# A change to a kernel

A Trainium2 kernel in raw Bass. Each change is traced through the code before it is run; then its result is given, and at the end why.

## The inputs

From the reference program:

~~~python
D_MODEL = 1024
BATCH = 1
SEQ = 512
DEPTH = 1
MEM_LEN = 256
HEAD_DIM = 64
ATTN_WIDTH = D_MODEL // 2
N_Q_HEADS = ATTN_WIDTH // HEAD_DIM
N_KV_HEADS = N_Q_HEADS // 4
Q_PER_KV = N_Q_HEADS // N_KV_HEADS
WINDOW = 128
BLOCK = 128
CONV_CH = D_MODEL // 4
CONV_WIDTH = 31
MEM_WIDTH = D_MODEL // 4
N_MEM_HEADS = MEM_WIDTH // HEAD_DIM
MIX_WIDTH = ATTN_WIDTH + CONV_CH + MEM_WIDTH
ROPE_THETA = 500000.0
ROPE_DIM = HEAD_DIM // 4
D_FF = 256 * math.ceil(8 * D_MODEL / 3 / 256)
EPS = 1e-6
Q_COLS = N_Q_HEADS * HEAD_DIM
KV_COLS = N_KV_HEADS * HEAD_DIM
GLU_COLS = 2 * CONV_CH
MQ_COLS = N_MEM_HEADS * HEAD_DIM
IN_COLS = Q_COLS + 2 * KV_COLS + GLU_COLS + MQ_COLS
SPLITS = [Q_COLS, Q_COLS + KV_COLS, Q_COLS + 2 * KV_COLS, Q_COLS + 2 * KV_COLS + GLU_COLS]
DEPTH_2 = 2
N_MIXERS = 2
N_HEADS = 16
N_KV_HEADS_2 = 4
GROUP = N_HEADS // N_KV_HEADS_2
IDX_HEADS = 8
IDX_DIM = 64
TOPK_MAX = 256
Q_BLOCK = 128
ROPE_THETA_2 = 10000.0
CONV_WIDTH_2 = 3
NORM_EPS = 1e-6
def setup_inputs(seed=0):
    out = dict(first_inputs(seed))
    for name, value in second_inputs(seed + 1).items():
        if name != "x":
            out[name + "_2"] = value
    return out
def setup_inputs(seed=0):
    import zlib
    import numpy as np
    out = dict(_drawn_inputs(seed))
    spreads = {}
    factors = {'g_q': 7.972,
     'g_k': 7.877,
     'sinks': 64.0,
     'b_dw': 3.859,
     'g_conv_ln': 2.918,
     'b_conv_ln': 8.0,
     'g_mem': 8.0,
     'g_mq': 8.0,
     'g_mk': 8.0,
     'norm1_g_2': 4.602,
     'norm2_g_2': 7.299,
     'attn_q_norm_g_2': 8.0,
     'attn_k_norm_g_2': 8.0,
     'idx_k_ln_g_2': 8.0,
     'idx_k_ln_b_2': 8.0}
    for name, (base, spread) in spreads.items():
        noise = np.random.default_rng([zlib.crc32(name.encode()), seed]).standard_normal(out[name].shape)
        drawn = base * np.exp(spread * noise) if base else spread * noise
        out[name] = __import__('jax').numpy.asarray(drawn.astype(out[name].dtype))
    for name, factor in factors.items():
        out[name] = (out[name] * factor).astype(out[name].dtype)
    return out
~~~

## The kernel

This version passes the check below. Parts that the changes do not touch are left out, as marked.

~~~python
from contextlib import ExitStack
import math
import numpy as np
import concourse.bass as bass
from concourse import mybir
ALU = mybir.AluOpType
ACT = mybir.ActivationFunctionType
F32 = mybir.dt.float32
F32R = mybir.dt.float32r
BF16 = mybir.dt.bfloat16
I32 = mybir.dt.int32
AX_X = mybir.AxisListType.X
P = 128
T = 512
D = 1024
KC = D // P
FF = 2816
FC = FF // P
M = 256
TT = T // P
MT = M // P
HD = 64
HV = HD + 1
RING = 4
LEAD = 3
WT = KC * P
DOWN_CUTS = (0, 6, 12, 17, 22)
UP_JOBS = 2 * FC
DOWN_JOBS = 4 * KC
ADA = 512
ADA_STEPS = 2 * 6 * D // ADA
ADA_PER_FFN = 8
# ... lines 33 to 62 left out
        self.sem, self.keys, self.given = sem, list(keys), 0
# ... lines 64 to 69 left out
def build(nc, A, out):
    ctx = ExitStack()
    with ctx:
        def sem(name):
            return ctx.enter_context(nc.semaphore(name))
        def keep(name, cols, dt=F32):
            return ctx.enter_context(nc.sbuf_tensor(name, [P, cols], dt))
        x = keep("x", KC * T)
        h_hi = keep("h_hi", KC * T, F32R)
        h_lo = keep("h_lo", KC * T, F32R)
        w_raw = keep("w_raw", RING * WT)
        w_hi = keep("w_hi", RING * WT, F32R)
        w_lo = keep("w_lo", RING * WT, F32R)
        tmp = keep("tmp", 4 * T)
        ssum = keep("ssum", T)
        ada_raw = keep("ada_raw", 2 * 2 * ADA)
        ada_sum = keep("ada_sum", ADA)
        ps = ctx.enter_context(nc.psum_tensor("ps", [P, 8 * T], F32))
        def stage_memory(wanted):
            with ExitStack() as s:
                return [s.enter_context(nc.sbuf_tensor(n, [P, c], dt)) for n, c, dt in wanted]
        hid_hi, hid_lo = stage_memory([("hid_hi", FC * T, F32R), ("hid_lo", FC * T, F32R)])
# ... lines 92 to 99 left out
        _, outA_lo, outA_hi = stage_memory([("under_outA", 4 * P, F32), ("outA_lo", KC * T, F32R), ("outA_hi", KC * T, F32R)])
        (matsB, _, qB, kB, vB, qi, ki, _, dmask, score, relu, pB, pTB, qnB, hsB, hrB, ropB, kraw,
         ident16B, mask16B, qscB, qnsB, osbB) = \
            stage_memory([
# ... lines 104 to 106 left out
                ("pTB", 4 * T, F32), ("qnB", 2 * T, F32), ("hsB", 2 * T, F32), ("hrB", T, F32), ("ropB", 2 * T, F32),
                ("kraw", T, F32), ("ident16B", P, BF16), ("mask16B", 2 * P, BF16), ("qscB", 64, F32), ("qnsB", 64, F32),
# ... lines 109 to 114 stand in the diff
        keep("stage_room", 2 * FC * T)
        ones = keep("ones", P)
        cols = keep("cols", NCOLS)
        modc = keep("modc", 2 * 6 * KC)
# ... lines 119 to 126 left out
        small = keep("small", 4 * 12)
        top8 = keep("top8", 8)
        shifted = keep("shifted", 8)
        qstd = keep("qstd", 8 * 8)
# ... lines 131 to 136 stand in the diff
        tab_one, tab_two, tab_sin, tab_cos = (ada_raw[:, n * T:(n + 1) * T] for n in range(4))
        def bank(n):
            return ps[:, n * T:(n + 1) * T]
        def chunk(t, k, width=T):
            return t[:, k * width:(k + 1) * width]
# ... lines 142 to 144 left out
        def f32(ap):
            return ap.bitcast(F32)
# ... lines 147 to 151 left out
        TILES_A = ["g0", "a0", "kA", "g1", "a1", "vA", "qA0", "qA1", "qA2", "qA3", "mq0", "mq1",
                   "mk0", "mk1", "mv0", "mv1"]
        TILES_B = ["ki", "wi", "qi0", "qi1", "qi2", "qi3", "vB0", "vB1", "kB0", "kB1"] + [f"qB{t}" for t in range(8)]
        first_job, at = {}, 0
# ... lines 156 to 167 left out
        w_in = [sem(f"w_in{s}") for s in range(RING)]
        w_hi_done = sem("w_hi_done")
        w_lo_done = sem("w_lo_done")
        job_done = sem("job_done")
        silu_done = sem("silu_done")
        hid_done = sem("hid_done")
        hid_hi_done = sem("hid_hi_done")
        hid_lo_done = sem("hid_lo_done")
# ... lines 176 to 207 left out
        out_done = sem("out_done")
# ... lines 209 to 214 stand in the diff
        SPREAD_AT = {n: (0, 2) if n else (1, 0) for n in RAW}
        SHIFTED = range(3, 7)
        def ada_from(n):
            return 2 if n == 0 else 1
# ... lines 219 to 304 left out
        PAIRS = PAIRS_A + PAIRS_B
# ... lines 306 to 408 left out
        def after(eng, marks, key):
            eng.wait_ge(marks.sem, marks.value[key])
# ... lines 411 to 416 stand in the diff
            def load(first, i, step, src):
                slot, width = first % RING, src.shape[-1]
                sp.wait_ge(w_lo_done, i * step + (first + 1))
                sp.dma_start(w_raw[:, slot * WT:slot * WT + width], src).then_inc(w_in[slot], 16)
# ... lines 421 to 424 left out
            def ffn(n):
                J = first_job[f"ffn{n}"]
                if n:
                    for s in range(4):
                        up_tile(n, 0, s)
# ... lines 430 to 436 stand in the diff
                             .rearrange("a p n -> (a p) n"))
            def project(stage, count):
                J = first_job[stage]
                with sp.Fori(0, count // 4) as i:
                    for s in range(4):
                        load(J + s, i, 4, tile_of(WEIGHTS[stage], i * 4 + s))
            sp.dma_start(cols[:, :], A["cols"]).then_inc(consts_in, 16)
# ... lines 444 to 451 left out
            def swap_halves(t):
# ... lines 453 to 464 left out
                half = 8 if t in TILES_A else HD // 2
# ... lines 466 to 494 left out
        def _(pool):
# ... lines 496 to 518 left out
            def split(first):
                slot = first % RING
                pool.wait_ge(w_hi_done, first + 1)
                pool.wait_ge(w_lo_done, first + RING)
                for half in range(2):
                    at = slot * WT + half * WT // 2
                    low = pool.tensor_tensor(w_lo[:, at:at + WT // 2], w_raw[:, at:at + WT // 2],
                                             f32(w_hi[:, at:at + WT // 2]), ALU.subtract)
                low.then_inc(w_lo_done, 1)
# ... lines 528 to 608 left out
        def _(pe):
# ... lines 610 to 622 left out
            def moving(k, lo=0, width=T):
                return h_hi[:, k * T + lo:k * T + lo + width], h_lo[:, k * T + lo:k * T + lo + width]
# ... lines 625 to 640 left out
            def first_two(js, n, pairs=1):
# ... lines 642 to 649 left out
                for pair in range(pairs):
                    last = pair == pairs - 1
# ... lines 652 to 666 left out
            def ffn(n):
                J = first_job[f"ffn{n}"]
                N = 2 * n
                def up(i, first=False, normed_first=None):
                    if first:
                        first_two(J, N, RAW_PAIRS.get(N, 1))
                    if normed_first == 0:
                        pe.wait_ge(hid_done, i * 2 + (n * FC + 1))
                        take(J + 1, i)
                        for k in range(KC):
                            pe.wait_ge(h_lo_done, N * KC + k + 1)
                            for s in range(2):
                                mm = product(None, bank(s), [(weights(J + s, k), moving(k))], k == 0, k == KC - 1)
                                if k == KC - 1:
                                    mm.then_inc(job_done, 1)
                    for s in range(2 * RAW_PAIRS.get(N, 1) if first else 2 if normed_first == 0 else 0, 4):
                        if s % 2 == 0:
                            pe.wait_ge(hid_done, i * 2 + (n * FC + s // 2 + 1))
                        take(J + s, i)
# ... lines 686 to 695 stand in the diff
                        take(js, i, 8)
                        c0, c1 = DOWN_CUTS[part], DOWN_CUTS[part + 1]
                        product(None, bank(4 + tile),
                                [(weights(js, c - c0), (chunk(hid_hi, c), chunk(hid_lo, c))) for c in range(c0, c1)],
                                part == 0, part == 3).then_inc(job_done, 1)
# ... lines 701 to 709 stand in the diff
                with pe.Fori(0, KC // 4) as i:
                    for s in range(4):
# ... lines 712 to 747 left out
            def tile_job(tiles, stage, m, n_norm, between):
# ... lines 749 to 752 left out
                dest = tile_bank(t)
# ... lines 754 to 1066 left out
        def _(act):
            def split(first, i, step):
                slot = first % RING
                act.wait_ge(w_in[slot], i * (16 * step // RING) + 16 * (first // RING + 1))
                act.wait_ge(job_done, i * step + (first + 1))
                act.activation(chunk(w_hi, slot, WT), chunk(w_raw, slot, WT), ACT.Copy).then_inc(w_hi_done, 1)
            def lead(first, i=0, step=4):
                if first + LEAD < JOBS or step > 4:
                    split(first + LEAD, i, step)
# ... lines 1076 to 1083 left out
            def norm(n, shift):
# ... lines 1085 to 1093 left out
                if n == 0:
                    for early in range(RING, RING + 2):
                        split(RAW[n] + early, 0, 4)
                for k in range(KC):
                    act.wait_ge(normed, KC * n + k + 1)
                    if k < KC - 1:
# ... lines 1100 to 1106 stand in the diff
                        act.activation(ada_sum[:, :], ada_sum[:, :], ACT.Silu).then_inc(silu_done, 1)
            def tables(which, sign):
                after(act, g_misc, (which, "clamp"))
                act.activation(tab_sin, tab_one, ACT.Sin, scale=sign).then_inc(a_misc.at((which, "sin")), 1)
                act.activation(tab_two, tab_one, ACT.Abs).then_inc(a_misc.at((which, "abs")), 1)
                after(act, a_misc, (which, "abs"))
                act.activation(tab_cos, tab_two, ACT.Sin, bias=tiny[:, 1:2], scale=-1.0)\
                    .then_inc(a_misc.at((which, "cos")), 1)
# ... lines 1115 to 1121 stand in the diff
                                lead(J + 3, i)
                        elif not (first and s == 0):
# ... lines 1124 to 1129 stand in the diff
                            act.wait_ge(gate_scaled, n + 2 if n else u + 1)
                            if n < 2:
                                act.activation(chunk(tmp, u), chunk(tmp, u), ACT.Silu).then_inc(silu_done, 1)
                            else:
                                act.activation(chunk(tmp, u), chunk(tmp, u), ACT.Silu, bias=shift_out(2 * n, 0))\
                                    .then_inc(silu_done, 1)
                        elif s % 2 == 0:
                            act.wait_ge(job_done, i * 4 + (J + s + 1 + RING))
                            act.wait_ge(hid_done, i * 2 + (F + 1))
                            act.activation(chunk(tmp, u), bank(s), ACT.Silu).then_inc(silu_done, 1)
                        else:
# ... lines 1141 to 1156 stand in the diff
                    tables(("tabA", "tabB")[n], col(("sign_a", "sign_b")[n]))
                if n < 3:
# ... lines 1159 to 1165 stand in the diff
                J = first_job[stage]
                with act.Fori(0, KC // 4) as i:
# ... lines 1168 to 1205 left out
            def query_std(which, count):
                mine = [QUERIES[which == "B"].index(t) for t in TURNED_SQUARES if t[1] == which]
                first, last = 2 * TT * mine[0], 2 * TT * (mine[-1] + 1)
# ... lines 1209 to 1213 left out
                act.activation(qstd[:, last:count], bank(4 if which == "B" else 7)[:, last:count], ACT.Sqrt, bias=tiny[:, 0:1],
                               scale=1.0 / HD).then_inc(a_misc.at("std" + which), 1)
# ... lines 1216 to 1414 left out
        def _(dve):
            def split(first, i=0, step=4):
                slot = first % RING
                dve.wait_ge(w_hi_done, i * step + (first + 1))
                dve.tensor_tensor(chunk(w_lo, slot, WT), chunk(w_raw, slot, WT), f32(chunk(w_hi, slot, WT)),
                                  ALU.subtract).then_inc(w_lo_done, 1)
            def lead(first, i=0, step=4):
                if first + LEAD < JOBS or step > 4:
                    split(first + LEAD, i, step)
# ... lines 1424 to 1431 left out
            def update_x(r, j, b, gates, job, i, step):
                dve.wait_ge(job_done, i * step + (job + 1 + RING))
                here = x[:, bass.ds(j * T, T)]
                dve.scalar_tensor_tensor(here, bank(b), gates[:, bass.ds(j, 1)], here, ALU.mult, ALU.add)\
                    .then_inc(x_done, 1)
# ... lines 1437 to 1441 left out
            def shift_through(n, q):
                job, acc = RAW[n] + q, shift_sum(n, q)
# ... lines 1444 to 1453 left out
            def norm(n, gain, shift):
# ... lines 1455 to 1464 left out
                rstd, ring = bank(6), 3
                if n == 0:
                    ring = 2
                    dve.tensor_copy(ssum[:, :], rstd).then_inc(rstd_kept, 1)
                    dve.wait_ge(rstd_kept, 1)
                    dve.wait_ge(job_done, 2 + RING)
                    dve.tensor_tensor(ada_sum[:, :], bank(0), ssum[:, :], ALU.mult).then_inc(gate_scaled, 1)
                    dve.tensor_tensor(chunk(tmp, 2), bank(1), ssum[:, :], ALU.mult).then_inc(up_scaled, 1)
                for k in range(KC + 1):
# ... lines 1474 to 1480 stand in the diff
                        dve.wait_ge(silu_done, 1)
# ... lines 1482 to 1488 stand in the diff
                    dve.tensor_copy(ssum[:, :], rstd).then_inc(rstd_kept, 1)
                    dve.wait_ge(rstd_kept, n + 1)
                if n in SHIFTED:
                    after(dve, p_misc, f"shift{n}")
                    for s in range(2):
                        width = shift_sum(n, s).shape[-1]
# ... lines 1495 to 1500 stand in the diff
                                         col(g, 0, KC), ALU.add, ALU.mult).then_inc(d_misc.at(f"geff{n}"), 1)
            def ffn(n, gain, shift, gates, next_gain=None):
                norm(2 * n, gain, shift)
# ... lines 1504 to 1526 left out
                def ada_total(a):
                    dve.wait_ge(ada_back_in, a * 64 + 64)
                    dve.tensor_reduce(ada_four[:, :], ada_back.rearrange("p (b q) -> p q b", q=4), AX_X, ALU.add)\
                        .then_inc(ada_four_done, 1)
# ... lines 1531 to 1544 stand in the diff
                            if totals and s == 3:
                                ada_total(i + (n * ADA_PER_FFN - ada_from(n) - 1))
# ... lines 1547 to 1568 left out
                        elif s % 2:
                            dve.wait_ge(job_done, i * 4 + (J + s + 1 + RING))
                            dve.wait_ge(silu_done, i * 2 + (n * FC + u + 1))
                            dve.wait_ge(hid_lo_done, i * 2 + (n * FC + u + 1))
                            dve.tensor_tensor(chunk(tmp, 2 + u), chunk(tmp, u), bank(s), ALU.mult)\
                                .then_inc(hid_done, 1)
# ... lines 1575 to 1587 stand in the diff
                                sum_x(2 * n + 1, i * 2 + t, t)
                            if next_gain is not None:
# ... lines 1590 to 1596 stand in the diff
                    up(ada_from(n), True)
# ... lines 1598 to 1605 stand in the diff
                    gains(2 * n - 2, f"n1_{n - 1}", 6 * n - 5, 12 * n)
                    gains(2 * n - 1, f"n2_{n - 1}", 6 * n - 2, 12 * n)
# ... lines 1608 to 1614 stand in the diff
                J = first_job[stage]
                clear_sum(r)
                for i in range(KC // 4):
                    for s in range(4):
                        if stage == "outC" or i * 4 + s + LEAD >= KC:
                            if i * 4 + s + LEAD == KC:
                                dve.wait_ge(w_lo_done, J + KC + RING)
# ... lines 1622 to 1667 left out
            def pair_max(pair, qns):
                n, q = keys_of(pair), query_column(pair)
                top_, shift = small2(0, pair), small2(1, pair)
# ... lines 1671 to 1693 left out
            def keep_turned(pair, pT, width):
                X = PAIRS.index(pair)
# ... lines 1696 to 2014 left out
    for n, (gate, up, down, l) in enumerate(ffns):
# ... lines 2016 to 2053 left out
~~~

## The check

Each version is built for the chip and then run in the instruction-level simulator with its race detector on. The run must end, and the outputs must be finite and agree with the reference within bounds. A version can fail by a data race, a semaphore race, a deadlock, NaN or inf, wrong values, a read of memory that it has not written, or a refusal by the build. The simulator fills memory that was never written with NaN and refuses most reads of bytes that still belong to an earlier tile.

## Change 1, to the kernel above

~~~diff
--- before.py
+++ after.py
@@ -109,6 +109,9 @@
                 ("osbB", 4 * P, F32)])
         _, ada_turned = stage_memory([("under_turned", 42 * T, F32), ("ada_turned", ADA, F32)])
         _, raw2_hi, raw2_lo = stage_memory([("under_raw2", 28 * T, F32), ("raw2_hi", KC * T, F32R), ("raw2_lo", KC * T, F32R)])
+        _, t_hi, t_lo = stage_memory([("under_t", 6 * T, F32), ("t_hi", 8 * T, F32R), ("t_lo", 8 * T, F32R)])
+        _, hid_whole = stage_memory([("under_hid", FC * T, F32), ("hid_whole", FC * T, F32)])
+        _, t_sum, h_whole = stage_memory([("under_sums", (FC + 10) * T, F32), ("t_sum", 4 * T, F32), ("h_whole", KC * T, F32)])
         zc, _, c_sb, tap, y_hi, y_lo = stage_memory([
             ("zc", 2 * (PAD_B + T), F32), ("roomC", 508, F32), ("c_sb", 2 * T, F32), ("tap", 2 * T, F32), ("y_hi", KC * T, F32R),
             ("y_lo", KC * T, F32R)])
@@ -131,6 +134,7 @@
         qinv = keep("qinv", 8 * 8)
         wi = keep("wi", TT * 8)
         spare = keep("spare", 1)
+        shift_gap = keep("shift_gap", KC // 2)
         ada_four = keep("ada_four", ADA // P)
         ada_room = nc.dram_tensor("ada_room", (P, 4 * TT), F32).ap()
         ada_part, ada_back = wi[:, 0:4 * TT], wi[:, 4 * TT:8 * TT]
@@ -209,6 +213,19 @@
         swaps_cleared = sem("swaps_cleared")
         pos_in = sem("pos_in")
         prep = sem("prep")
+        t_sum_done = sem("t_sum_done")
+        t_hi_done = sem("t_hi_done")
+        t_lo_done = sem("t_lo_done")
+        shift_gap_done = sem("shift_gap_done")
+        w_sum_done = sem("w_sum_done")
+        first_hi_done = sem("first_hi_done")
+        first_lo_done = sem("first_lo_done")
+        third_hi_done = sem("third_hi_done")
+        third_lo_done = sem("third_lo_done")
+        part_done = sem("part_done")
+        part_kept = sem("part_kept")
+        up_sum_done = sem("up_sum_done")
+        gate_sum_done = sem("gate_sum_done")
         RAW = {n: first_job[stage] for n, stage in enumerate(("ffn0", "mixA", "ffn1", "mixB", "ffn2", "mixC", "ffn3"))}
         RAW_PAIRS = {n: 2 if n == 0 else 1 for n in RAW}
         TOTAL_AT = {n: (0, 1) if n else (0, KC - 2) for n in RAW}
@@ -411,6 +428,54 @@
         def after_nth(eng, marks, n):
             if n >= 0:
                 eng.wait_ge(marks.sem, n + 1)
+        HT = T // 2
+        HW = WT // 2
+        UNIT0 = 4
+        UNITS = FC - UNIT0
+        SEVEN = (3,)
+        PART = {"A11": 1, "A12": 2, "S2": 3, "S1": 4, "S3": 5}
+        KEPT = {"A11": 1, "S2": 2, "S1": 3, "S3": 4}
+        W_SUM = {"S3": 1, "S1": 2, "S2": 3, "S4": 4}
+        def unit_job(n, u):
+            return first_job[f"ffn{n}"] + 2 * u
+        def nth_unit(n, u):
+            return UNITS * SEVEN.index(n) + u - UNIT0
+        def half_of(n, name):
+            slot = {"A11": 0, "A12": 0, "S3": 1, "S2": 2, "S4": 2, "S1": 3, "A22": 3}[name]
+            at = ((first_job[f"ffn{n}"] + slot) % RING) * WT
+            return at + (HW if name in ("A12", "S4", "A22") else 0)
+        def raw_half(n, u, which):
+            slot = (unit_job(n, u) + which // 2) % RING
+            return w_raw[:, slot * WT + (which % 2) * HW:slot * WT + (which % 2 + 1) * HW]
+        def raw_arrived(eng, n, u, i, which):
+            job = unit_job(n, u) + which
+            eng.wait_ge(w_in[job % RING], i * 16 + 16 * (job // RING + 1))
+        def unit_bank(u, what):
+            at = {"a": (0, 2), "b": (1, 3), "c": (4, 5), "e": (6, 7)}[what][u % 2]
+            return ps[:, at * T:at * T + HT]
+        def two_banks(first, second):
+            return ps.rearrange("p (h t) -> p h t", t=T)[:, first:second + 1:second - first, 0:HT]
+        def gate_banks(u):
+            return two_banks(*((1, 4), (3, 5))[u % 2])
+        def up_banks(u):
+            return two_banks(*((0, 6), (2, 7))[u % 2])
+        def gate_sum(u):
+            return chunk(tmp, u % 2)
+        def kept_part(u, name):
+            if name in ("A11", "S2"):
+                at = (u % 2) * T + (HT if name == "S2" else 0)
+            else:
+                at = 2 * T + (HT if name == "S1" else 0)
+            return tmp[:, at:at + HT]
+        def sum_room(n):
+            return ada_raw[:, 0:HW]
+        def t_place(t, k):
+            return t[:, k * WT:(k + 1) * WT]
+        def t_room(k, f=None):
+            at = (k % 2) * WT
+            return t_sum[:, at:at + WT] if f is None else t_sum[:, at + f * HT:at + (f + 1) * HT]
+        def fresh(n, k, ring):
+            return chunk(h_whole, k) if n % 2 == 0 and n // 2 in SEVEN else chunk(tmp, k % ring)
         block = ctx.enter_context(nc.Block())
         @block.sync
         def _(sp):
@@ -430,7 +495,10 @@
                 with sp.Fori(1, FC // 2) as i:
                     for s in range(4):
                         up_tile(n, i, s)
-                with sp.Fori(0, KC) as j:
+                if n in SEVEN:
+                    for s in range(8):
+                        load(J + UP_JOBS + s, 0, 4, A[f"down{n}"][s % 2, :, DOWN_CUTS[s // 2] * P:DOWN_CUTS[s // 2 + 1] * P])
+                with sp.Fori(2 if n in SEVEN else 0, KC) as j:
                     for s in range(4):
                         load(J + UP_JOBS + s, j, 4,
                              A[f"down{n}"][bass.ds(j, 1), :, DOWN_CUTS[s] * P:DOWN_CUTS[s + 1] * P]
@@ -686,10 +754,46 @@
                         ready = (lambda k: pe.wait_ge(h_lo_done, N * KC + k + 1)) if s == normed_first else None
                         product(ready, bank(s), [(weights(J + s, k), moving(k)) for k in range(KC)], True, True)\
                             .then_inc(job_done, 1)
-                def down(i):
+                def half_product(dest, name, moving_of, first, last):
+                    at = half_of(n, name)
+                    for c in range(KC // 2):
+                        cut = slice(at + c * P, at + (c + 1) * P)
+                        m_hi, m_lo = moving_of(c)
+                        pe.matmul(dest, w_hi[:, cut], m_hi, start=first and c == 0, stop=False, skip_group_check=not first)
+                        pe.matmul(dest, w_hi[:, cut], m_lo, start=False, stop=False, skip_group_check=not first)
+                        mm = pe.matmul(dest, w_lo[:, cut], m_hi, start=False, stop=c == KC // 2 - 1, skip_group_check=not first)
+                    return mm
+                def t_moving(f):
+                    return lambda k: (t_hi[:, k * WT + f * HT:k * WT + (f + 1) * HT],
+                                      t_lo[:, k * WT + f * HT:k * WT + (f + 1) * HT])
+                def h_moving(row, half):
+                    return lambda k: moving(row * (KC // 2) + k, half * HT, HT)
+                def unit(i, e):
+                    u = UNIT0 + e
+                    m, F, g = nth_unit(n, u), n * FC + u, unit_job(n, u)
+                    a, b, c = (unit_bank(u, what) for what in "abc")
+                    pe.wait_ge(hid_done, i * 2 + (F + 1))
+                    pe.wait_ge(first_lo_done, i * 2 + (m + 1))
+                    half_product(a, "A11", h_moving(0, 0), True, False).then_inc(part_done, 1)
+                    half_product(b, "A12", h_moving(1, 0), True, True).then_inc(part_done, 1)
+                    pe.wait_ge(w_lo_done, i * 4 + (g + 1 + RING))
+                    pe.wait_ge(part_kept, i * 8 + (4 * m + KEPT["A11"]))
+                    half_product(a, "S2", t_moving(1), False, False).then_inc(part_done, 1)
+                    pe.wait_ge(w_lo_done, i * 4 + (g + 2 + RING))
+                    half_product(c, "S1", t_moving(0), True, False).then_inc(part_done, 1)
+                    pe.wait_ge(third_lo_done, i * 2 + (m + 1))
+                    pe.wait_ge(part_kept, i * 8 + (4 * m + KEPT["S2"]))
+                    half_product(a, "S3", t_moving(2), False, False).then_inc(part_done, 1)
+                    pe.wait_ge(part_kept, i * 8 + (4 * m + KEPT["S1"]))
+                    half_product(c, "S4", h_moving(1, 1), False, True).then_inc(job_done, 1)
+                    pe.wait_ge(part_kept, i * 8 + (4 * m + KEPT["S3"]))
+                    half_product(a, "A22", t_moving(3), False, True).then_inc(job_done, 1)
+                def down(i, by_parts=False):
                     for s in range(8):
-                        tile, part = s // 4, s % 4
+                        tile, part = (s % 2, s // 2) if by_parts else (s // 4, s % 4)
                         js = J + UP_JOBS + s
+                        if by_parts and part == 0:
+                            pe.wait_ge(hid_done, n * FC + FC - 2 + tile + 3)
                         pe.wait_ge(hid_lo_done, n * FC + DOWN_CUTS[part + 1] + 2)
                         if part == 0:
                             pe.wait_ge(x_done, i * 2 + (8 * (2 * n + 1) + tile - 1))
@@ -701,9 +805,17 @@
                 up(0, True, 2)
                 if n == 0:
                     up(1, False, 0)
-                with pe.Fori(2 if n == 0 else 1, FC // 2) as i:
-                    up(i)
-                with pe.Fori(0, KC // 2) as i:
+                if n in SEVEN:
+                    up(1)
+                    pe.wait_ge(t_lo_done, KC // 2 * (SEVEN.index(n) + 1))
+                    with pe.Fori(0, UNITS // 2) as i:
+                        for e in range(2):
+                            unit(i, e)
+                    down(0, True)
+                else:
+                    with pe.Fori(2 if n == 0 else 1, FC // 2) as i:
+                        up(i)
+                with pe.Fori(1 if n in SEVEN else 0, KC // 2) as i:
                     down(i)
             def project(stage, r, ready_sem, ready, hi, lo):
                 J = first_job[stage]
@@ -1100,7 +1212,7 @@
                         act.wait_ge(raw_read, (KC - 1) * n + k + 1)
                     else:
                         act.wait_ge(job_done, RAW[n] + 2 * RAW_PAIRS[n] + RING)
-                    act.activation(chunk(h_hi, k), chunk(tmp, k % (2 if n == 0 else 3)), ACT.Identity, bias=shift[:, k:k + 1])\
+                    act.activation(chunk(h_hi, k), fresh(n, k, 2 if n == 0 else 3), ACT.Identity, bias=shift[:, k:k + 1])\
                         .then_inc(h_hi_done, 1)
                     if n == 0 and k == 1:
                         act.wait_ge(gate_scaled, 1)
@@ -1115,7 +1227,7 @@
             def ffn(n, shift, next_gain=None):
                 norm(2 * n, shift)
                 J = first_job[f"ffn{n}"]
-                def up(i, first=False):
+                def up(i, first=False, others=False):
                     for s in range(4):
                         if first and n == 0:
                             if s == 0:
@@ -1124,6 +1236,8 @@
                             lead(J + s, i)
                         u = s // 2
                         F = n * FC + u
+                        if others and s >= 2:
+                            t_high(s - 2)
                         if first and s == 0 and n == 0:
                             pass
                         elif first and s % 2 == 0 and u < RAW_PAIRS.get(2 * n, 0):
@@ -1141,16 +1255,117 @@
                             act.wait_ge(hid_done, i * 2 + (F + 3))
                             act.activation(hid_hi[:, bass.ds(i * (2 * T) + u * T, T)], chunk(tmp, 2 + u), ACT.Copy)\
                                 .then_inc(hid_hi_done, 1)
-                def down(i, last):
+                def hidden_high(u, i=0):
+                    act.wait_ge(hid_done, i * 2 + (n * FC + u + 3))
+                    act.activation(hid_hi[:, bass.ds(i * (2 * T) + u * T, T)],
+                                   (hid_whole if u >= UNIT0 else tmp)[:, (u if u >= UNIT0 else 2 + u % 2) * T:
+                                                                      (u + 1 if u >= UNIT0 else 3 + u % 2) * T], ACT.Copy)\
+                        .then_inc(hid_hi_done, 1)
+                def gate_silu(u):
+                    act.wait_ge(job_done, unit_job(n, u) + 1 + RING)
+                    act.wait_ge(hid_done, n * FC + u + 1)
+                    act.activation(chunk(tmp, u % 2), bank(2 * (u % 2)), ACT.Silu).then_inc(silu_done, 1)
+                def t_high(k):
+                    act.wait_ge(t_sum_done, 4 * (KC // 2 * SEVEN.index(n) + k + 1))
+                    act.activation(t_place(t_hi, k), t_room(k), ACT.Copy, scale=-1.0).then_inc(t_hi_done, 1)
+                def first_high_of(u, i, e):
+                    raw_arrived(act, n, u, i * 2, 0)
+                    if u == UNIT0 and e is None:
+                        act.wait_ge(job_done, unit_job(n, u) + 1)
+                    else:
+                        act.wait_ge(part_done, i * 10 + (5 * nth_unit(n, u - 1) + PART["A12"]))
+                    at = half_of(n, "A11")
+                    act.activation(w_hi[:, at:at + WT], w_raw[:, (unit_job(n, u) % RING) * WT:(unit_job(n, u) % RING + 1) * WT],
+                                   ACT.Copy).then_inc(first_hi_done, 1)
+                def third_high_of(u, i, e):
+                    act.wait_ge(w_sum_done, i * 8 + (4 * nth_unit(n, u) + W_SUM["S3"]))
+                    if u == UNIT0 and e is None:
+                        act.wait_ge(job_done, unit_job(n, u) + 2)
+                    else:
+                        act.wait_ge(part_done, i * 10 + (5 * nth_unit(n, u - 1) + PART["S3"]))
+                    at = half_of(n, "S3")
+                    act.activation(w_hi[:, at:at + HW], sum_room(n), ACT.Copy).then_inc(third_hi_done, 1)
+                def second_high_of(u, i, which):
+                    act.wait_ge(w_sum_done, i * 8 + (4 * nth_unit(n, u) + W_SUM[("S4", "S1")[which]]))
+                    act.wait_ge(job_done, i * 4 + (unit_job(n, u) + 1 + which if u > UNIT0 else unit_job(n, u) + 3 + which))
+                    at, slot = half_of(n, ("S2", "S1")[which]), (unit_job(n, u) + which) % RING
+                    act.activation(w_hi[:, at:at + WT], w_raw[:, slot * WT:(slot + 1) * WT], ACT.Copy).then_inc(w_hi_done, 1)
+                def keep_part(i, u, name):
+                    m = nth_unit(n, u)
+                    act.wait_ge(part_done, i * 10 + (5 * m + PART[name]))
+                    if name == "A11":
+                        act.wait_ge(hid_done, i * 2 + (n * FC + u + 1))
+                    if name == "S1":
+                        act.wait_ge(hid_done, i * 2 + (n * FC + u + 2))
+                    act.activation(kept_part(u, name), unit_bank(u, "c" if name == "S1" else "a"), ACT.Copy)\
+                        .then_inc(part_kept, 1)
+                def unit(i, e, last=False):
+                    u = UNIT0 + e
+                    v = u + 1
+                    keep_part(i, u, "A11")
+                    if last:
+                        hidden_high(UNIT0)
+                        early_down(0)
+                    else:
+                        first_high_of(v, i, e)
+                    keep_part(i, u, "S2")
+                    keep_part(i, u, "S1")
+                    keep_part(i, u, "S3")
+                    if last:
+                        early_down(1)
+                        early_down(2)
+                    else:
+                        third_high_of(v, i, e)
+                        second_high_of(v, i, 0)
+                    act.wait_ge(gate_sum_done, i * 2 + (nth_unit(n, u) + 1))
+                    act.activation(gate_sum(u), gate_sum(u), ACT.Silu).then_inc(silu_done, 1)
+                    if not last:
+                        second_high_of(v, i, 1)
+                def early_down(s):
+                    job, m = J + UP_JOBS + s, nth_unit(n, FC - 1)
+                    slot = job % RING
+                    act.wait_ge(w_in[slot], 16 * (job // RING + 1))
+                    if s < 2:
+                        act.wait_ge(part_done, 5 * m + PART[("A12", "S3")[s]])
+                    else:
+                        act.wait_ge(job_done, job + 1)
+                    act.activation(chunk(w_hi, slot, WT), chunk(w_raw, slot, WT), ACT.Copy).then_inc(w_hi_done, 1)
+                def units():
+                    up(0, True, others=True)
+                    lead(J + 4)
+                    t_high(2)
+                    gate_silu(2)
+                    t_high(3)
+                    first_high_of(UNIT0, 0, None)
+                    hidden_high(2)
+                    third_high_of(UNIT0, 0, None)
+                    gate_silu(3)
+                    second_high_of(UNIT0, 0, 0)
+                    hidden_high(3)
+                    second_high_of(UNIT0, 0, 1)
+                    with act.Fori(0, UNITS // 2 - 1) as i:
+                        for e in range(2):
+                            unit(i, e)
+                    unit(UNITS // 2 - 1, 0)
+                    unit(UNITS // 2 - 1, 1, last=True)
+                def down(i, last, by_parts=False):
                     for s in range(8):
                         if not (last and s >= 8 - LEAD):
                             split(J + UP_JOBS + s + LEAD, i, 8)
+                        if by_parts and s < 4:
+                            for u in range(UNIT0 + 1 if s == 0 else UNIT0 + 2 + 4 * s, UNIT0 + 6 + 4 * s):
+                                if (s, u) == (0, UNIT0 + 1):
+                                    act.wait_ge(job_done, J + UP_JOBS + RING)
+                                hidden_high(u)
                         if s % 4 == 3 and n < 3:
                             square_x(2 * n + 1, i * 2 + s // 4, s // 4)
                             raw_high(i * 2 + s // 4, next_gain)
-                up(0, True)
-                with act.Fori(1, FC // 2) as i:
-                    up(i)
+                if n in SEVEN:
+                    units()
+                else:
+                    up(0, True)
+                    with act.Fori(1, FC // 2) as i:
+                        up(i)
                 if n in (1, 2):
                     after(act, d_misc, f"geff{2 * n - 1}")
                 if n < 2:
@@ -1159,7 +1374,8 @@
                     with act.Fori(0, KC // 2) as i:
                         down(i, False)
                 else:
-                    with act.Fori(0, KC // 2 - 1) as i:
+                    down(0, False, by_parts=True)
+                    with act.Fori(1, KC // 2 - 1) as i:
                         down(i, False)
                     down(KC // 2 - 1, True)
             def project(stage, r, next_gain):
@@ -1474,7 +1690,7 @@
                     if k < KC:
                         if k >= ring:
                             dve.wait_ge(h_lo_done, KC * n + k - ring + 1)
-                        dve.scalar_tensor_tensor(chunk(tmp, k % ring), chunk(x, k), gain[:, k:k + 1], rstd,
+                        dve.scalar_tensor_tensor(fresh(n, k, ring), chunk(x, k), gain[:, k:k + 1], rstd,
                                                  ALU.mult, ALU.mult).then_inc(normed, 1)
                     if n == 0 and k == 3:
                         dve.wait_ge(up_scaled, 1)
@@ -1482,7 +1698,7 @@
                         dve.tensor_tensor(chunk(tmp, 2), ada_sum[:, :], chunk(tmp, 2), ALU.mult).then_inc(hid_done, 1)
                     if k:
                         dve.wait_ge(h_hi_done, KC * n + k)
-                        dve.scalar_tensor_tensor(chunk(h_lo, k - 1), chunk(tmp, (k - 1) % ring), shift[:, k - 1:k],
+                        dve.scalar_tensor_tensor(chunk(h_lo, k - 1), fresh(n, k - 1, ring), shift[:, k - 1:k],
                                                  f32(chunk(h_hi, k - 1)), ALU.add, ALU.subtract)\
                             .then_inc(h_lo_done, 1)
                 if n:
@@ -1495,6 +1711,10 @@
                         copied = dve.tensor_copy(shift_out(n, s)[0:width, :],
                                                  bank(7)[0:width, 8 + 2 * (n - 3) + s:9 + 2 * (n - 3) + s])
                     copied.then_inc(d_misc.at(f"shift{n}"), 1)
+                if n % 2 == 0 and n // 2 in SEVEN:
+                    dve.tensor_tensor(shift_gap[:, :], shift[:, 0:KC // 2], shift[:, KC // 2:KC], ALU.subtract)\
+                        .then_inc(shift_gap_done, 1)
+                    dve.wait_ge(shift_gap_done, SEVEN.index(n // 2) + 1)
             def gains(n, g, scale_at, need):
                 dve.wait_ge(ada_done, need + 1)
                 dve.scalar_tensor_tensor(geff[:, n * KC:(n + 1) * KC], modc[:, scale_at * KC:(scale_at + 1) * KC], 1.0,
@@ -1531,14 +1751,20 @@
                     dve.wait_ge(ada_four_done, a + 1)
                     dve.tensor_tensor(modc[:, bass.ds(a * 4, 4)], ada_four[:, :],
                                       cols[:, bass.ds(a * 4 + COLS["ada_b"][0], 4)], ALU.add).then_inc(ada_done, 1)
-                def up(i, modulation, first=False, totals=False):
+                def up(i, modulation, first=False, totals=False, others=False):
                     for s in range(4):
+                        if others and s == 2:
+                            t_sums(0)
                         if first and n == 0:
                             if s == 0:
                                 lead(J + 3, i)
                         elif not (first and s == 0):
                             lead(J + s, i)
                         u = s // 2
+                        if others and s >= 2:
+                            t_low(s - 2)
+                            if s == 2:
+                                t_sums(1)
                         if modulation:
                             for k in range(2 * s, 2 * s + 2):
                                 modulate(i + (n * ADA_PER_FFN - ada_from(n)), k)
@@ -1575,13 +1801,130 @@
                             hidden_low(i, u)
                     if modulation:
                         ada_partial(i + (n * ADA_PER_FFN - ada_from(n)))
-                def down(i, last):
+                def t_sums(k):
+                    first, near, far = 4 * (KC // 2 * SEVEN.index(n) + k), chunk(h_whole, k), chunk(h_whole, k + KC // 2)
+                    low, up_shift = slice(0, HT), shift[:, k + KC // 2:k + KC // 2 + 1]
+                    high = slice(HT, T)
+                    dve.tensor_tensor(t_room(k, 0), near[:, high], near[:, low], ALU.subtract).then_inc(t_sum_done, 1)
+                    dve.scalar_tensor_tensor(t_room(k, 2), near[:, high], shift_gap[:, k:k + 1], far[:, high],
+                                             ALU.add, ALU.subtract).then_inc(t_sum_done, 1)
+                    dve.wait_ge(t_sum_done, first + 1)
+                    dve.scalar_tensor_tensor(t_room(k, 1), far[:, high], up_shift, t_room(k, 0),
+                                             ALU.add, ALU.subtract).then_inc(t_sum_done, 1)
+                    dve.wait_ge(t_sum_done, first + 3)
+                    dve.scalar_tensor_tensor(t_room(k, 3), far[:, low], up_shift, t_room(k, 1),
+                                             ALU.add, ALU.subtract).then_inc(t_sum_done, 1)
+                def t_low(k):
+                    dve.wait_ge(t_hi_done, KC // 2 * SEVEN.index(n) + k + 1)
+                    dve.scalar_tensor_tensor(t_place(t_lo, k), t_room(k), -1.0, f32(t_place(t_hi, k)),
+                                             ALU.mult, ALU.subtract).then_inc(t_lo_done, 1)
+                def third_sum(u, i):
+                    raw_arrived(dve, n, u, i * 2, 0)
+                    raw_arrived(dve, n, u, i * 2, 1)
+                    dve.tensor_tensor(sum_room(n), raw_half(n, u, 0), raw_half(n, u, 2), ALU.add).then_inc(w_sum_done, 1)
+                def first_sum(u, i):
+                    dve.wait_ge(w_sum_done, i * 8 + (4 * nth_unit(n, u) + W_SUM["S3"]))
+                    dve.tensor_tensor(raw_half(n, u, 2), raw_half(n, u, 2), raw_half(n, u, 3), ALU.add).then_inc(w_sum_done, 1)
+                def second_sum(u, i):
+                    dve.wait_ge(first_lo_done, i * 2 + (nth_unit(n, u) + 1))
+                    dve.wait_ge(w_sum_done, i * 8 + (4 * nth_unit(n, u) + W_SUM["S1"]))
+                    dve.tensor_tensor(raw_half(n, u, 0), raw_half(n, u, 0), raw_half(n, u, 2), ALU.add).then_inc(w_sum_done, 1)
+                def fourth_sum(u, i):
+                    dve.wait_ge(w_sum_done, i * 8 + (4 * nth_unit(n, u) + W_SUM["S2"]))
+                    dve.tensor_tensor(raw_half(n, u, 1), raw_half(n, u, 1), raw_half(n, u, 0), ALU.add).then_inc(w_sum_done, 1)
+                def first_low_of(u, i):
+                    at, slot = half_of(n, "A11"), unit_job(n, u) % RING
+                    dve.wait_ge(first_hi_done, i * 2 + (nth_unit(n, u) + 1))
+                    dve.tensor_tensor(w_lo[:, at:at + WT], chunk(w_raw, slot, WT), f32(w_hi[:, at:at + WT]),
+                                      ALU.subtract).then_inc(first_lo_done, 1)
+                def third_low_of(u, i):
+                    at = half_of(n, "S3")
+                    dve.wait_ge(third_hi_done, i * 2 + (nth_unit(n, u) + 1))
+                    dve.tensor_tensor(w_lo[:, at:at + HW], sum_room(n), f32(w_hi[:, at:at + HW]),
+                                      ALU.subtract).then_inc(third_lo_done, 1)
+                def second_low_of(u, i, which):
+                    at, slot = half_of(n, ("S2", "S1")[which]), (unit_job(n, u) + which) % RING
+                    dve.wait_ge(w_hi_done, i * 4 + (unit_job(n, u) + which + 1))
+                    dve.tensor_tensor(w_lo[:, at:at + WT], chunk(w_raw, slot, WT), f32(w_hi[:, at:at + WT]),
+                                      ALU.subtract).then_inc(w_lo_done, 1)
+                def up_and_gate(u):
+                    dve.wait_ge(job_done, unit_job(n, u) + 2 + RING)
+                    dve.wait_ge(silu_done, n * FC + u + 1)
+                    dve.wait_ge(hid_lo_done, n * FC + u + 1)
+                    dve.tensor_tensor(chunk(tmp, 2 + u % 2), chunk(tmp, u % 2), bank(2 * (u % 2) + 1), ALU.mult)\
+                        .then_inc(hid_done, 1)
+                def whole_low(u):
+                    dve.wait_ge(hid_hi_done, n * FC + u + 1)
+                    here = chunk(hid_whole if u >= UNIT0 else tmp, u if u >= UNIT0 else 2 + u % 2)
+                    dve.tensor_tensor(chunk(hid_lo, u), here, f32(chunk(hid_hi, u)), ALU.subtract).then_inc(hid_lo_done, 1)
+                def unit(i, e, last=False):
+                    u = UNIT0 + e
+                    v, m = u + 1, nth_unit(n, u)
+                    if last:
+                        whole_low(UNIT0)
+                        split(J + UP_JOBS)
+                    else:
+                        third_sum(v, i)
+                        first_sum(v, i)
+                        first_low_of(v, i)
+                        second_sum(v, i)
+                        fourth_sum(v, i)
+                    dve.wait_ge(part_kept, i * 8 + (4 * m + KEPT["S3"]))
+                    dve.tensor_tensor(unit_bank(u, "e"), kept_part(u, "S3"), kept_part(u, "S1"), ALU.add).then_inc(up_sum_done, 1)
+                    if last:
+                        split(J + UP_JOBS + 1)
+                    else:
+                        third_low_of(v, i)
+                    dve.wait_ge(job_done, i * 4 + (unit_job(n, u) + 1 + RING))
+                    both = gate_sum(u).rearrange("p (h t) -> p h t", h=2)
+                    dve.tensor_tensor(both, both, gate_banks(u), ALU.add).then_inc(gate_sum_done, 1)
+                    if last:
+                        split(J + UP_JOBS + 2)
+                    else:
+                        second_low_of(v, i, 0)
+                    dve.wait_ge(job_done, i * 4 + (unit_job(n, u) + 2 + RING))
+                    dve.wait_ge(silu_done, i * 2 + (n * FC + u + 1))
+                    dve.wait_ge(up_sum_done, i * 2 + (m + 1))
+                    dve.scalar_tensor_tensor(hid_whole[:, bass.ds(i * (2 * T) + u * T, T)].rearrange("p (h t) -> p h t", h=2),
+                                             up_banks(u), -1.0, both, ALU.mult, ALU.mult).then_inc(hid_done, 1)
+                    if not last:
+                        second_low_of(v, i, 1)
+                def units():
+                    up(0, False, True, others=True)
+                    t_sums(2)
+                    lead(J + 4)
+                    t_low(2)
+                    t_sums(3)
+                    up_and_gate(2)
+                    whole_low(2)
+                    t_low(3)
+                    third_sum(UNIT0, 0)
+                    first_sum(UNIT0, 0)
+                    first_low_of(UNIT0, 0)
+                    second_sum(UNIT0, 0)
+                    fourth_sum(UNIT0, 0)
+                    third_low_of(UNIT0, 0)
+                    second_low_of(UNIT0, 0, 0)
+                    up_and_gate(3)
+                    whole_low(3)
+                    second_low_of(UNIT0, 0, 1)
+                    with dve.Fori(0, UNITS // 2 - 1) as i:
+                        for e in range(2):
+                            unit(i, e)
+                    unit(UNITS // 2 - 1, 0)
+                    unit(UNITS // 2 - 1, 1, last=True)
+                def down(i, last, by_parts=False):
                     for s in range(8):
                         if last and n in (1, 2) and 8 - LEAD <= s < 10 - LEAD:
                             shift_through(2 * n + 1, s - (8 - LEAD))
                         if not (last and (n != 2 and s >= 8 - LEAD or s == 7)):
                             split(J + UP_JOBS + s + LEAD, i, 8)
-                        if s % 4 == 3:
+                        if by_parts and s < 4:
+                            for u in range(UNIT0 + 1 if s == 0 else UNIT0 + 2 + 4 * s, UNIT0 + 6 + 4 * s):
+                                whole_low(u)
+                        if by_parts and s >= 6:
+                            update_x(2 * n + 1, s - 6, s - 2, gates, J + UP_JOBS + s, 0, 8)
+                        if s % 4 == 3 and not by_parts:
                             t = s // 4
                             update_x(2 * n + 1, i * 2 + t, 4 + t, gates, J + UP_JOBS + s, i, 8)
                             if n < 3:
@@ -1590,7 +1933,10 @@
                                 raw_low(2 * n + 1, i * 2 + t, next_gain)
                         if last and n == 2 and s == 7:
                             split(J + UP_JOBS + s + LEAD, i, 8)
-                up(0, False, True)
+                if n in SEVEN:
+                    units()
+                else:
+                    up(0, False, True)
                 if n == 0:
                     up(1, False)
                 if n < 3:
@@ -1598,8 +1944,8 @@
                     with dve.Fori(ada_from(n) + 1, ada_from(n) + ADA_PER_FFN) as i:
                         up(i, True, totals=True)
                     dve.wait_ge(ada_part_done, (n + 1) * ADA_PER_FFN)
-                with dve.Fori(ada_from(n) + ADA_PER_FFN if n < 3 else 1, FC // 2) as i:
-                    up(i, False)
+                    with dve.Fori(ada_from(n) + ADA_PER_FFN, FC // 2) as i:
+                        up(i, False)
                 if n < 3:
                     ada_total((n + 1) * ADA_PER_FFN - 1)
                 if n in (1, 2):
@@ -1608,7 +1954,9 @@
                     after(dve, d_misc, f"geff{2 * n - 1}")
                 if n < 3:
                     clear_sum(2 * n + 1)
-                with dve.Fori(0, KC // 2 - 1) as i:
+                if n in SEVEN:
+                    down(0, False, by_parts=True)
+                with dve.Fori(1 if n in SEVEN else 0, KC // 2 - 1) as i:
                     down(i, False)
                 down(KC // 2 - 1, True)
             def project(stage, r, gates, next_gain):
~~~

### Trace

1. Hunks in order.
- Memory: `t_hi`/`t_lo` (6T..14T, 14T..22T), `hid_whole` (22T..44T), `t_sum` (32T..36T) and `h_whole` (36T..44T) overlay the stage room; `shift_gap` is 16 bytes per partition.
- Thirteen semaphores are added.
- Helpers: `SEVEN = (3,)`, `UNIT0 = 4`, `UNITS = 18`, `half_of`, `raw_arrived`, the bank views and `fresh`.
- Sync: for n = 3 the first eight down loads become part-major, and the loop then starts at j = 2.
- PE: `half_product`, `unit`, `down(by_parts)`.
- ACT: norm reads `fresh`; `t_high`, the weight splits, `keep_part`, the unit loop and `hidden_high` are added.
- DVE: norm uses `fresh`; `shift_gap`, the T sums, the weight sums, the low parts, the unit loop and the down order are added.

2. Does the algebra hold? Call the gate halves A11, A12 and the up halves A21, A22. The code forms s3 = A11+A21, s1 = A21+A22, s2 = A11+s1, s4 = A12+s2. With the second row negated these equal S3, -S1, -S2, S4 of the seven-product scheme.
`t_room` holds T1, T2, -T3, -T4, and `scale=-1.0` gives -T1, -T2, T3, T4. The products s1·(-T1) and s2·(-T2) have the right sign, and A22·T4 is minus the product with the negated row. The second row comes out as minus up, which `up_banks(u), -1.0, both, ALU.mult, ALU.mult` restores. The shift terms fit too: `shift_gap` is near minus far, and T1 needs no shift. The algebra is right.

3. Do the overlays collide? The room is 44T: under_hid 22T plus 22T, and 32T+4T+8T, both reach 44T. `t_hi` lies over `hid_hi` chunks 6 to 21. During the units only chunks 0 to 4 of `hid_hi` are written; chunk 5 waits `act.wait_ge(job_done, J + UP_JOBS + RING)`, after the last PE unit. `hid_lo` chunk u is written from `hid_whole` chunk u in place. `t_sum` and `h_whole` sit under `hid_whole` chunks 10 and up, which are written many units after their last read. No collision appears in the printed lines; who reads `raw2_*` around this norm is left out.

4. PSUM operands. The final product reads one PSUM tensor and one SBUF tensor, `up_sum` reads SBUF twice and writes fp32 to PSUM, and the gate sum has one PSUM input. The Trainium skill allows a VectorE instruction at most one tensor input from PSUM, so these are legal.

5. Accumulation: `half_product(a, "S2", ..., False, False)` adds onto the bank that A11 started, after ACT has kept the partial sum. Bank c starts with S1 and continues with S4. Each bank has its own group, and for u even a, b, c, e are banks 0, 1, 4, 6, for u odd 2, 3, 5, 7. They are disjoint.

6. Ring accounting now, starting with the known rate. The loader is `sp.wait_ge(w_lo_done, i * step + (first + 1))` followed by one DMA with `.then_inc(w_in[slot], 16)`. Splitting job j leaves `w_lo_done` at j+1+RING, as PE's `g + 1 + RING` shows. So loading job j needs the split of job j-4. ACT's old `split` waits `i * (16 * step // RING) + 16 * (first // RING + 1)`, which is 16 more per trip at step 4.
A trip of the unit loop covers two units, which is four jobs, so each slot again gains one load, or 16.

7. What does the new wait ask? `raw_arrived` waits `i * 16 + 16 * (job // RING + 1)`, with `job = unit_job(n, u) + which`. Its callers pass `i * 2`: `raw_arrived(dve, n, u, i * 2, 0)`, `raw_arrived(dve, n, u, i * 2, 1)` and `raw_arrived(act, n, u, i * 2, 0)`. The wait therefore grows by 32 per trip. Does some other count per trip double, so that 32 is right? `first_lo_done`, `first_hi_done` and `hid_done` step by 2 because they count units; `w_lo_done` and `job_done` step by 4 because they count jobs; but `w_in` is one semaphore per slot and steps by 16.

8. First trips by hand. Before the loop and at i = 0 the term is zero, so units 4, 5 and 6 pass: `third_sum(UNIT0, 0)`, then v = 5 and v = 6.
At i = 1, e = 0, v = 5 means real unit 7, gate job J+14. Write q = (J+10)//4. Its own load brings that slot to 16(q+2). The DVE wait is 32+16(q+1) = 16(q+3), which is the value after job J+18 has landed in the same slot.

9. Can J+18 land first? Its load waits `w_lo_done >= J+19`. That is the value after the split of job J+14, which here is `second_low_of(v, i, 0)` of the same unit. It stands after `third_sum(v, i)` in the same DVE program, and DVE is stopped inside `third_sum`. No other printed code raises `w_lo_done` for this unit; Pool's `split(first)` callers are left out, but it waits for `w_hi_done` of its job, which ACT has not produced.

10. ACT reaches the same place: unit(1, 0) calls `first_high_of(v, i, e)`, which waits the same 16(q+3) for slot (J+14) mod 4. Sync stops at the load of J+18 at the latest, PE stops inside unit 6 waiting for `part_kept`. Nothing frees the ring: a cycle DVE → sync load → `w_lo_done` → DVE. Trip i = 2 and the last Python calls with i = 8 would only be further off.

11. Remaining places, briefly. `sum_room` is reused for the next unit only after `third_low_of`, which waited for ACT's read. `second_sum` overwrites half 0 only after `first_lo_done`, so A11's ACT and DVE readers are done. The part-major down order pairs job s with tile s % 2 and part s // 2 in both the loads and PE.

12. Weighing: steps 2 to 5 and 11 turn up no definite fault in the printed lines. Step 9 is certain on every schedule, since the count demanded can come only from a load that depends on the waiting instruction. The forecast is that ffn 3 stops on the second trip of its unit loop, with DVE and ACT waiting on `w_in` for ever.

Verdict before the run: it deadlocks (chance of passing: 4 in 100).

### Result

The version failed with a data race.

~~~text
RaceCondition: Single-core race (core 0)
WRITE(w_hi) without proper synchronization with prior op READ(w_hi) which is PE instruction #7996, but this WRITE is only synchronized with PE instructions through #7994.
Prior Instruction I-6755 :  PE Matmult out=[dt.float32@ps_set+2048:[[4096, 128], [1, 256]]] in=[dt.float32r@h_lo_set+2304:[[4096, 128], [1, 256]], dt.float32r@w_hi_set+512:[[4096, 128], [1, 128]]] start_tensor_calc=False stop_tensor_calc=False tile_size=(128, 128) tile_position=(0, 0) 
Current Instruction I-9550 : ACT Activation wait:S[job_done]>=R[Activation_tmp_9547] out=[dt.float32r@w_hi_set:[[4096, 128], [1, 1024]]] in=[dt.float32@w_raw_set:[[4096, 128], [1, 1024]], 0, 1, 0] func=ActivationFunctionType.Copy  update:S[w_hi_done]++1
~~~

## Trying a fix

The PE read is S4's second matmul on an even unit u: bank 4, `h_lo` chunk 4 plus 256, `w_hi` column 512. The ACT write of `w_hi` 0 to 1023 is `second_high_of(v, i, 0)` with v = u + 1. `third_high_of` ordered it behind S3, likely #7994. Its own wait, at i = 0, is J+2v+1: S4 of unit u raises `job_done` to J+2u+5 = J+2v+3, A22 to J+2v+4. The branch `+ 1 + which if u > UNIT0` is therefore two jobs short for both weight slots; UNIT0's `+ 3 + which` is right for every unit. Independently, steps 7 to 10 found a hidden deadlock: `raw_arrived` receives two units per trip and must multiply by 8, since each slot gains 16 per trip.

~~~diff
--- before.py
+++ after.py
@@ -450,5 +450,5 @@
         def raw_arrived(eng, n, u, i, which):
             job = unit_job(n, u) + which
-            eng.wait_ge(w_in[job % RING], i * 16 + 16 * (job // RING + 1))
+            eng.wait_ge(w_in[job % RING], i * 8 + 16 * (job // RING + 1))
         def unit_bank(u, what):
             at = {"a": (0, 2), "b": (1, 3), "c": (4, 5), "e": (6, 7)}[what][u % 2]
@@ -1288,5 +1288,5 @@
                 def second_high_of(u, i, which):
                     act.wait_ge(w_sum_done, i * 8 + (4 * nth_unit(n, u) + W_SUM[("S4", "S1")[which]]))
-                    act.wait_ge(job_done, i * 4 + (unit_job(n, u) + 1 + which if u > UNIT0 else unit_job(n, u) + 3 + which))
+                    act.wait_ge(job_done, i * 4 + (unit_job(n, u) + 3 + which))
                     at, slot = half_of(n, ("S2", "S1")[which]), (unit_job(n, u) + which) % RING
                     act.activation(w_hi[:, at:at + WT], w_raw[:, slot * WT:(slot + 1) * WT], ACT.Copy).then_inc(w_hi_done, 1)
~~~

ACT now overwrites S2|S4 only after S4 of the previous unit, and S1|A22 only after A22; DVE's low parts follow through `w_hi_done`. Both products need only kept parts that ACT has already issued, so the later waits close no cycle. At i = 8 the arrival term is 128, eight loads per slot, as unit 21 needs. The remaining risk is a later fault in the down handover or in left-out lines; the printed counts there agree. Chance of passing: 87 in 100.

The patched version passed the check.

The pass fits the cause and shows both waits satisfiable, not that either hunk suffices alone: the hang of steps 7 to 10 was never reached in a run. The patch cures the race. It gives up only the overlap that raced, ACT refilling a `w_hi` slot under S4 or A22; the new counts are those that the two products leave. The patched version was not run on a chip.

## Why change 1 failed

Before the change, `split` refilled the slot that job j-4 had read, so `first + 1`, the count job j-4 leaves, protected it. The units refill the same two `half_of` places every two jobs; the old count then names the unit before last. The second rule: `w_in` gains 16 per load, and a trip loads each slot once.

These rules come from the code; the Trainium skill's architecture page adds that engines synchronize only through semaphores. A chip could therefore feed S4 the next unit's weights: real harm, not run.

The trace in hindsight. No step visited the `job_done` wait in `second_high_of`. Step 11, "Remaining places, briefly", checked the reuse of `sum_room` and of raw half 0, but not that of the `w_hi` slots, which ACT refills while PE uses them. Comparing the wait's two branches would have shown the gap, since both must release the previous unit's weights.

Step 12's forecast and the verdict, a deadlock, were wrong for this run; its "turn up no definite fault" rested on steps that had not looked at this wait. Step 3 also slips in saying that `t_hi` lies over `hid_hi` chunks 6 to 21: `t_hi` covers 6 to 13 and `t_lo` 14 to 21, which does not change its conclusion.

The race can show in trip i = 0, before the stop of steps 8 to 10. The arithmetic of those steps holds, so the hang is a real second fault by the code, though no run reached it.

To carry over. When a weight ring slot is refilled inside a software pipeline, work out for each refill the semaphore value left by the last matmul that reads that slot, including a half kept for a late product, and check, in both the first-unit and the steady branch, that the refill's own wait, or an earlier one that orders it, reaches that value.
